# A change to a kernel

A Trainium2 kernel in Tile for eight cores. Each change is traced through the code before it is run; then its result is given, and at the end why.

## The inputs

From the reference program:

~~~python
D_MODEL = 1024
BATCH = 1
SEQ = 1024
DEPTH = 1
N_Q_HEADS = 16
N_KV_HEADS = 4
HEAD_DIM = 64
ROT_DIM = HEAD_DIM // 4
ROPE_THETA = 500000.0
WINDOW = 128
BLOCK = 128
CONV_DIM = D_MODEL
CONV_WIDTH = 31
D_FF = 4 * D_MODEL
N_BRANCH = 2
EPS = 1e-6
Q_W = N_Q_HEADS * HEAD_DIM
KV_W = N_KV_HEADS * HEAD_DIM
GATE_W = N_BRANCH * D_MODEL
IN_W = Q_W + 2 * KV_W + 2 * CONV_DIM + GATE_W
kernel_name = "hybrid_swa_sink_conformer_conv_gated_block"
_drawn_inputs = setup_float32
def setup_float32(seed: int = 0) -> dict:
    key = jax.random.key(0)
    ks = jax.random.split(key, 20)
    f32 = jnp.float32
    n = lambda k, shape, scale: jax.random.normal(k, shape, f32) * scale
    L = DEPTH
    return {
        "x": n(ks[0], (BATCH, SEQ, D_MODEL), 1.0),
        "norm1_g": 1.0 + n(ks[1], (L, D_MODEL), 0.02),
        "w_in": n(ks[2], (L, D_MODEL, IN_W), D_MODEL ** -0.5),
        "gate_b": n(ks[3], (L, GATE_W), 0.02),
        "q_norm_g": 1.0 + n(ks[4], (L, HEAD_DIM), 0.02),
        "k_norm_g": 1.0 + n(ks[5], (L, HEAD_DIM), 0.02),
        "sinks": n(ks[6], (L, N_Q_HEADS), 0.5),
        "w_attn_out": n(ks[7], (L, Q_W, D_MODEL), Q_W ** -0.5),
        "conv_w": n(ks[8], (L, CONV_WIDTH, CONV_DIM), CONV_WIDTH ** -0.5),
        "conv_b": n(ks[9], (L, CONV_DIM), 0.02),
        "conv_norm_g": 1.0 + n(ks[10], (L, CONV_DIM), 0.02),
        "conv_norm_b": n(ks[11], (L, CONV_DIM), 0.02),
        "w_conv_out": n(ks[12], (L, CONV_DIM, D_MODEL), CONV_DIM ** -0.5),
        "w_out": n(ks[13], (L, D_MODEL, D_MODEL), D_MODEL ** -0.5),
        "norm2_g": 1.0 + n(ks[14], (L, D_MODEL), 0.02),
        "w_up": n(ks[15], (L, D_MODEL, D_FF), D_MODEL ** -0.5),
        "w_down": n(ks[16], (L, D_FF, D_MODEL), D_FF ** -0.5),
    }
def setup_float32(seed=0):
    import zlib
    import numpy as np
    out = dict(_drawn_inputs(seed))
    spreads = {}
    factors = {'norm1_g': 6.23,
     'gate_b': 8.0,
     'q_norm_g': 8.0,
     'k_norm_g': 8.0,
     'sinks': 200.0,
     'conv_b': 15.528,
     'conv_norm_g': 79.833,
     'conv_norm_b': 76.433,
     'norm2_g': 8.784}
    for name, (base, spread) in spreads.items():
        noise = np.random.default_rng([zlib.crc32(name.encode()), seed]).standard_normal(out[name].shape)
        drawn = base * np.exp(spread * noise) if base else spread * noise
        out[name] = __import__('jax').numpy.asarray(drawn.astype(out[name].dtype))
    for name, factor in factors.items():
        out[name] = (out[name] * factor).astype(out[name].dtype)
    return out
def setup_inputs():
    return {k: jnp.asarray(v).astype(jnp.bfloat16) for k, v in setup_float32(0).items()}
~~~

## The kernel

This version passes the check below.

~~~python
import functools
import numpy as np
import concourse.bass as bass
from concourse import mybir
from concourse.libnrt import (
    TRN2_NUM_CORES_PER_NODE,
    PhysicalAddress,
    get_dma_mask_from_physical,
    logical_to_physical_core_id,
)
from concourse.kernels.custom_comms.operand import DstId, remote_transfer
NODE = TRN2_NUM_CORES_PER_NODE
ALU = mybir.AluOpType
ACTF = mybir.ActivationFunctionType
BF = mybir.dt.bfloat16
F32 = mybir.dt.float32
I32 = mybir.dt.int32
EPS = 1e-6
SYNC = mybir.DependencyInfo(mybir.DependencyClass.Sync, mybir.DependencyReason.DATA)
NEG = -1.0e30
RING = 9
CHUNKS = (256, 256, 256, 256)
ALL8 = ("core_a", "core_b", "hbm")
def input_shard_spec():
    return {
        "x": (None, ALL8, None),
        "w_up": (None, None, "hbm"),
        "w_down": (None, "hbm", None),
    }
@functools.cache
def phys_map(par):
    return {
        logical_to_physical_core_id(lg, par, trn_type="TRN2"): lg for lg in range(NODE)
    }
@functools.cache
def inv_map(par):
    return {v: k for k, v in phys_map(par).items()}
def low_engines(mask, n):
    got = [e for e in range(16) if mask >> e & 1][:n]
    assert len(got) == n
    return sum(1 << e for e in got)
@functools.cache
def route(par, phys, r, n):
    lg = phys_map(par)[phys]
    pd = inv_map(par)[lg - lg % 8 + r]
    return pd, low_engines(get_dma_mask_from_physical(phys, pd), n)
@functools.cache
def n_arms():
    same = all(
        phys_map(0)[p] == phys_map(1)[p]
        and all(route(0, p, r, 8) == route(1, p, r, 8) for r in range(8))
        for p in range(NODE)
    )
    return NODE if same else 4 * NODE
def send(tc, cc, sem, src, dst_of, rank_of, n, arrivals=None):
    for arm in tc.SwitchCoreId([mybir.EngineType.Pool], n=n_arms()):
        rank = arm.logical % 8
        pd, mask = route(arm.node_id_4 & 1, arm.pa.phys, rank_of(rank), n)
        pa = PhysicalAddress.from_phys(pd)
        cc.remote_dma_fused(
            [
                remote_transfer(
                    dst_ids=[DstId(rid=pa.rid, pnc=pa.pnc)],
                    dma_engine_mask=mask,
                    remote_sem=sem.sem,
                    src=src,
                    dst=dst_of(rank),
                )
            ]
        )
        if arrivals is not None and rank == 0:
            cc.wait_inc(sem, arrivals[0], acquire=arrivals[1])
def rope_table():
    inv = 1.0 / (np.float32(500000.0) ** (np.arange(0, 16, 2, dtype=np.float32) / 16))
    pos = np.arange(1024, dtype=np.float32)
    ang = (pos[:, None] * inv[None, :].astype(np.float32)).astype(np.float32)
    c, s = np.cos(ang), np.sin(ang)
    t = np.zeros((8, 128, 34), np.float32)
    t[:, :, 0:16] = np.concatenate([c, c], 1).reshape(8, 128, 16)
    t[:, :, 16:32] = np.concatenate([-s, s], 1).reshape(8, 128, 16)
    t[1:, :, 32] = 1.0
    t[0, :, 33] = NEG
    return t
def bc(ap, shape):
    return ap.to_broadcast(shape)
def kernel(tc, ins, outs):
    nc = tc.nc
    ET = mybir.EngineType
    with (
        tc.sbuf_pool(name="cst", bufs=1) as cst,
        tc.sbuf_pool(name="wts", bufs=1) as wts,
        tc.sbuf_pool(name="act", bufs=1) as act,
        tc.psum_pool(name="psp", bufs=1) as psp,
        tc.manual_schedule(engines={ET.PE, ET.Activation, ET.DVE, ET.Pool}),
    ):
        emit(tc, nc, ins, outs[0][0], cst, wts, act, psp)
def emit(tc, nc, ins, out, cst, wts, act, psp):
    V, S, G, T = nc.vector, nc.scalar, nc.gpsimd, nc.tensor
    w_in = ins["w_in"][0].rearrange("(k p) f -> p k f", p=128)
    LNEXP, EXPTANH = "natural_log_exp_and_others", "exp_and_others"
    S.preload_act_table_set(LNEXP)
    def ps_f32(name):
        return psp.tile([128, 512], F32, name=name, tag="b", bufs=6)
    def ps_tr(name):
        return psp.tile([128, 8, 128], BF, name=name, tag="t", bufs=2)
    def flat(ap):
        return ap.rearrange("p i n -> p (i n)")
    x_sb = act.tile([128, 1024], BF, name="x_sb")
    nc.sync.dma_start(out=x_sb[:], in_=ins["x"][0])
    cvec = cst.tile([8, 5, 128], BF, name="cvec")
    def vec(i, nm, eng=G):
        eng.dma_start(
            out=cvec[:, i, :], in_=ins[nm][0].rearrange("(t p) -> t p", p=128)
        )
    vec(0, "norm1_g", nc.scalar)
    cw = cst.tile([32, 1024], BF, name="cw")
    V.memset(cw[:], 0.0)
    nc.scalar.dma_start(out=cw[0:31, :], in_=ins["conv_w"][0])
    gqs = cst.tile([128, 64], BF, name="gqs")
    gks = cst.tile([128, 64], BF, name="gks")
    snk_b = cst.tile([128, 16], BF, name="snk_b")
    nc.scalar.dma_start(out=gks[:], in_=ins["k_norm_g"][0].partition_broadcast(128))
    ident = cst.tile([128, 128], BF, name="ident")
    warm = cst.tile([128, 128], BF, name="warm")
    V.memset(warm[:], 0.0)
    G.memset(ident[:], 1.0)
    G.affine_select(
        out=ident[:],
        in_=ident[:],
        compare_op=ALU.is_equal,
        fill=0.0,
        base=0,
        pattern=[[-1, 128]],
        channel_multiplier=1,
    )
    tab_d = nc.inline_tensor(rope_table(), name="rope_tab")
    tab = cst.tile([128, 34], F32, name="tab")
    pid = nc.gpsimd.partition_id()
    G.dma_start(
        out=tab[:],
        in_=tab_d[bass.ds(pid, 1), :, :].rearrange("a p f -> p (a f)"),
    )
    gbv = cst.tile([8, 128], BF, name="gbv")
    for b in range(2):
        G.dma_start(
            out=gbv[4 * b : 4 * b + 4, :],
            in_=ins["gate_b"][0, bass.ds(pid % 2 * 512 + b * 1024, 512)].rearrange(
                "(t p) -> t p", p=128
            ),
        )
    sp_id = nc.sync.partition_id()
    sp_half = sp_id % 2 * 512
    in_flight = []
    def later(out, in_):
        return lambda: nc.sync.dma_start(out=out, in_=in_)
    small = [later(gqs[:], ins["q_norm_g"][0].partition_broadcast(128))]
    small.append(later(snk_b[:], ins["sinks"][0].partition_broadcast(128)))
    for i, nm in enumerate(("norm2_g", "conv_b", "conv_norm_g", "conv_norm_b")):
        src = ins[nm][0].rearrange("(t p) -> t p", p=128)
        small.append(later(cvec[:, 1 + i, :], src))
    def queue(out, in_):
        d = nc.sync.dma_start(out=out, in_=in_)
        if len(in_flight) >= 3:
            tc.add_manual_dep(d.ins, in_flight[-3].ins.name, SYNC)
        in_flight.append(d)
        if len(in_flight) > 2 and small:
            small.pop(0)()
    def load(shape, name, src):
        w = wts.tile(shape, BF, name=name, tag="wa", bufs=RING)
        n = shape[1] // 2
        for a in range(2):
            queue(w[:, a * n : a * n + n, :], src[:, a * n : a * n + n, :])
        return w
    wg = []
    def load_gate(b, half):
        if not half:
            wg.append(
                wts.tile([128, 8, 512], BF, name=f"wg{b}", tag="wa", bufs=RING)
            )
        c0 = 3584 + b * 1024 + half * 256
        queue(
            wg[b][:, :, half * 256 : half * 256 + 256],
            w_in[:, :, bass.ds(sp_half + c0, 256)],
        )
    wkv = load([128, 8, 512], "wkv", w_in[:, :, 1024:1536])
    wq = [
        load([128, 8, 512], f"wq{j}", w_in[:, :, j * 512 : (j + 1) * 512])
        for j in range(2)
    ]
    load_gate(0, 0)
    wc = []
    for j in range(4):
        w = wts.tile([128, 8, 2, 256], BF, name=f"wc{j}", tag="wa", bufs=RING)
        for h in (1, 0):
            c0 = 1536 + h * 1024 + j * 256
            queue(w[:, :, h, :], w_in[:, :, c0 : c0 + 256])
        wc.append(w)
    for b, half in ((0, 1), (1, 0), (1, 1)):
        load_gate(b, half)
    mask = cst.tile([128, 256], F32, name="mask")
    G.memset(mask[:], 0.0)
    G.affine_select(
        out=mask[:, 0:128],
        in_=mask[:, 0:128],
        compare_op=ALU.is_ge,
        fill=NEG,
        base=-1,
        pattern=[[1, 128]],
        channel_multiplier=-1,
    )
    G.affine_select(
        out=mask[:, 128:256],
        in_=mask[:, 128:256],
        compare_op=ALU.is_ge,
        fill=NEG,
        base=0,
        pattern=[[-1, 128]],
        channel_multiplier=1,
    )
    ones_d = cst.tile([128, 128], BF, name="ones_d")
    G.memset(ones_d[:], 1.0 / 1024)
    epst = cst.tile([128, 1], F32, name="epst")
    V.memset(epst[:], EPS)
    def rsqrt(o, i):
        S.activation(o, i, ACTF.Ln, bias=epst[:])
        S.activation(o, o, ACTF.Exp, scale=-0.5)
    hrecv = act.tile([128, 8, 32], BF, name="hrecv")
    kvr = act.tile([128, 772], BF, name="kvr")
    hTp = act.tile([128, 8, 128], BF, name="hTp")
    tgR = act.tile([128, 2, 4, 128], BF, name="tgR")
    hpart = act.tile([128, 8, 128], BF, name="hpart")
    prec = [act.tile([128, 512], BF, name=f"prec{c}") for c in range(2)]
    allo = [act.tile([128, 8, n], BF, name=f"allo{c}") for c, n in enumerate(CHUNKS)]
    for c, a in enumerate(allo):
        eng = V if c % 2 else G
        eng.memset(flat(a[:]).bitcast(F32), 0.0)
    kvo = act.tile([128, 772], BF, name="kvo")
    vo = kvo[:, 512:772].rearrange("p (h d) -> p h d", h=4)
    vr = kvr[:, 512:772].rearrange("p (h d) -> p h d", h=4)
    G.memset(vo[:, :, 64:65], 1.0)
    glu = act.tile([128, 8, 164], BF, name="glu")
    G.memset(glu[:, :, 160:164], 0.0)
    with tc.collective(
        replica_groups=[list(range(8))],
        shared_outs=[hrecv[:], kvr[:], hpart[:], hTp[:], tgR[:]]
        + [p[:] for p in prec]
        + [a[:] for a in allo],
        sems=7 + len(CHUNKS),
    ) as cc:
        def pair(r):
            return r ^ 1
        def after(r):
            return (r + 1) % 8
        junk = act.tile([128, 1024], BF, name="n1_sq", tag="b2", bufs=3)
        ss1 = act.tile([128, 1], F32, name="ss1")
        rs1 = act.tile([128, 1], F32, name="rs1")
        S.activation(junk[:], x_sb[:], ACTF.Square, scale=1.0 / 32, accum_out=ss1[:])
        rsqrt(rs1[:], ss1[:])
        pw = psp.tile([128, 128], F32, name="pw", tag="t", bufs=2)
        def keep_warm(n):
            for _ in range(n):
                T.matmul(pw[:], lhsT=warm[:], rhs=warm[:], start=True, stop=True)
        keep_warm(32)
        ptc = psp.tile([128, 8, 128], BF, name="ptc", tag="b", bufs=6)
        T.transpose(ptc[:, 0, 0:8], cvec[:, 0, :], ident[0:8, 0:8])
        cv = cst.tile([128, 6, 8], F32, name="cv")
        h_bf = act.tile([128, 1024], BF, name="h_bf", tag="b2", bufs=3)
        V.tensor_scalar(h_bf[:], x_sb[:], rs1[:], None, op0=ALU.mult)
        V.tensor_copy(cv[:, 0, :], ptc[:, 0, 0:8])
        hT = act.tile([128, 8, 128], BF, name="hT")
        pts = [ps_tr("pt_h0"), ps_tr("pt_h1")]
        for k in (0, 1, 2, 5, 6, 7, 3, 4):
            T.transpose(
                pts[k // 5][:, k, :], h_bf[:, k * 128 : (k + 1) * 128], ident[:]
            )
        V.tensor_tensor(
            hT[:, 0:5], pts[0][:, 0:5], bc(cv[:, 0, 0:5].unsqueeze(2), [128, 5, 128]),
            op=ALU.mult,
        )
        for k in range(5, 8):
            S.mul(hT[:, k, :], pts[1][:, k, :], cv[:, 0, k : k + 1])
        send(tc, cc, cc.sems[0], hT[:], lambda r: hTp[:], pair, 16)
        ptw = ps_tr("ptw")
        for i in range(8):
            T.transpose(
                ptw[:, i, 0:32], cw[:, i * 128 : (i + 1) * 128], ident[0:32, 0:32]
            )
        wT = cst.tile([128, 8, 32], F32, name="wT")
        S.mul(wT[:], ptw[:, :, 0:32], 0.5)
        i4 = cst.tile([128, 32], BF, name="i4")
        with nc.allow_low_precision("0/1 sum"):
            V.tensor_reduce(
                out=i4[:],
                in_=ident[:].rearrange("p (t c) -> p c t", t=4),
                axis=mybir.AxisListType.X,
                op=ALU.add,
            )
        w4 = cst.tile([128, 8, 4, 8], F32, name="w4")
        for t in range(4):
            for q in range(4):
                V.tensor_copy(
                    w4[32 * t : 32 * t + 32, :, q, :],
                    wT[32 * q : 32 * q + 32, :, t:32:4],
                )
        d4 = wts.tile([128, 8, 32, 32], BF, name="d4", tag="d4")
        def taps(i, eng):
            eng.tensor_tensor(
                d4[:, i],
                bc(w4[:, i].rearrange("p q g -> p (q g)").unsqueeze(2), [128, 32, 32]),
                bc(i4[:].unsqueeze(1), [128, 32, 32]),
                op=ALU.mult,
            )
        for i in range(2, 5):
            taps(i, G)
        def proj(name, w):
            p = ps_f32(name)
            for k in range(8):
                T.matmul(
                    p[:],
                    lhsT=hT[:, k, :],
                    rhs=w[:, k, :],
                    start=(k == 0),
                    stop=(k == 7),
                )
            return p
        gqk = cst.tile([128, 20, 64], F32, name="gqk")
        V.tensor_copy(gqk[:, 16:20, :], bc(gks[:].unsqueeze(1), [128, 4, 64]))
        taps(0, V)
        V.tensor_scalar(
            gqk[:, 0:16, :],
            bc(gqs[:].unsqueeze(1), [128, 16, 64]),
            0.125,
            None,
            op0=ALU.mult,
        )
        pkv = proj("pkv", wkv)
        T.transpose(ptc[:, 5, 0:8], gbv[:], ident[0:8, 0:8])
        qkf = act.tile([128, 20, 64], F32, name="qkf", tag="w5", bufs=2)
        qks = act.tile([128, 20, 64], F32, name="qks", tag="w5", bufs=2)
        qkb = act.tile([128, 20, 64], BF, name="qkb", tag="c1")
        ssq = act.tile([128, 20], F32, name="ssq")
        rsq = act.tile([128, 20], F32, name="rsq")
        ra = act.tile([128, 20, 16], F32, name="ra")
        rb = act.tile([128, 20, 16], F32, name="rb")
        kd = act.tile([128, 4, 2, 64], BF, name="kd")
        qT = act.tile([128, 8, 128], BF, name="qT")
        def qk_sq(p, h0, n):
            hs = slice(h0, h0 + n)
            pv = p[:, 0 : n * 64].rearrange("p (h d) -> p h d", d=64)
            S.activation(qks[:, hs, :], pv, ACTF.Square, scale=0.125)
        def qk_rms(p, h0, n):
            hs = slice(h0, h0 + n)
            V.reduce_sum(out=ssq[:, hs], in_=qks[:, hs, :], axis=mybir.AxisListType.X)
            rsqrt(rsq[:, hs], ssq[:, hs])
        def qk_scale(p, h0, n):
            hs = slice(h0, h0 + n)
            pv = p[:, 0 : n * 64].rearrange("p (h d) -> p h d", d=64)
            V.tensor_tensor(
                qkf[:, hs, :], pv, bc(rsq[:, hs].unsqueeze(2), [128, n, 64]), op=ALU.mult
            )
        def qk_rope(h0, n, E):
            hs = slice(h0, h0 + n)
            E.tensor_tensor(
                ra[:, hs, :], qkf[:, hs, 0:16], gqk[:, hs, 0:16], op=ALU.mult
            )
            E.tensor_tensor(qkb[:, hs, :], qkf[:, hs, :], gqk[:, hs, :], op=ALU.mult)
            for a in range(2):
                E.tensor_tensor(
                    rb[:, hs, a * 8 : a * 8 + 8],
                    ra[:, hs, 8 - a * 8 : 16 - a * 8],
                    bc(tab[:, 16 + a * 8 : 24 + a * 8].unsqueeze(1), [128, n, 8]),
                    op=ALU.mult,
                )
            E.tensor_tensor(
                ra[:, hs, :],
                ra[:, hs, :],
                bc(tab[:, 0:16].unsqueeze(1), [128, n, 16]),
                op=ALU.mult,
            )
            E.tensor_tensor(qkb[:, hs, 0:16], ra[:, hs, :], rb[:, hs, :], op=ALU.add)
        qk_sq(pkv, 16, 4)
        qk_rms(pkv, 16, 4)
        V.tensor_scalar(cv[:, 5, :], ptc[:, 5, 0:8], 0.5, None, op0=ALU.mult)
        S.copy(vo[:, :, 0:64], pkv[:, 256:512].rearrange("p (h d) -> p h d", h=4))
        pq0 = proj("pq0", wq[0])
        pq1 = proj("pq1", wq[1])
        qk_sq(pq0, 0, 8)
        qk_scale(pkv, 16, 4)
        qk_rope(16, 4, V)
        for a in range(2):
            V.tensor_copy(kd[:, :, a, :], qkb[:, 16:20, :])
        qk_sq(pq1, 8, 8)
        qk_rms(pq0, 0, 8)
        pt = ps_tr("pt_k")
        for g in range(4):
            T.transpose(pt[:, g, :], kd[:, g].rearrange("p a d -> p (a d)"), ident[:])
        S.copy(kvo[:, 0:512], flat(pt[:, 0:4, :]))
        qk_rms(pq1, 8, 8)
        send(tc, cc, cc.sems[1], kvo[:], lambda r: kvr[:], after, 8)
        S.preload_act_table_set(EXPTANH)
        qk_scale(pq0, 0, 8)
        qk_scale(pq1, 8, 8)
        qk_rope(0, 8, V)
        qk_rope(8, 8, G)
        taps(5, G)
        taps(1, G)
        snk = cst.tile([128, 16], F32, name="snk")
        V.tensor_copy(snk[:], snk_b[:])
        V.tensor_scalar(
            mask[:, 0:128], mask[:, 0:128], tab[:, 33:34], None, op0=ALU.add
        )
        tgO = act.tile([128, 2, 4, 128], BF, name="tgO")
        tgP = act.tile([128, 2, 4, 128], BF, name="tgP", tag="c2")
        def gates_mm(b, src, name, p=None, tiles=range(4)):
            p = p or ps_f32(f"pgt{name}{b}")
            for i in tiles:
                for k in range(8):
                    T.matmul(
                        p[:, i * 128 : (i + 1) * 128],
                        lhsT=wg[b][:, k, i * 128 : (i + 1) * 128],
                        rhs=src[:, k, :],
                        start=(k == 0),
                        stop=(k == 7),
                    )
            return p
        def gates_act(b, p, dst, tiles=range(4)):
            for i in tiles:
                S.activation(
                    dst[:, b, i, :],
                    p[:, i * 128 : (i + 1) * 128],
                    ACTF.Tanh,
                    bias=cv[:, 5, 4 * b + i : 4 * b + i + 1],
                    scale=0.5,
                )
        hsend = act.tile([128, 8, 32], BF, name="hsend")
        x4 = act.tile([128, 8, 4, 160], BF, name="x4", tag="x4")
        def conv_mm(c, p=None, hs=(1, 0)):
            p = p or ps_f32(f"pc{c}")
            for h in hs:
                for i in range(2):
                    for k in range(8):
                        T.matmul(
                            p[:, h * 256 + i * 128 : h * 256 + (i + 1) * 128],
                            lhsT=wc[c][:, k, h, i * 128 : (i + 1) * 128],
                            rhs=hT[:, k, :],
                            start=(k == 0),
                            stop=(k == 7),
                        )
            return p
        def conv_sig(c, p):
            sg = act.tile([128, 256], F32, name=f"sg{c}", tag="f2", bufs=4)
            S.activation(sg[:], p[:, 256:512], ACTF.Tanh, scale=0.5)
            return sg
        def conv_glu(c, p, sg):
            V.scalar_tensor_tensor(
                glu[:, 2 * c : 2 * c + 2, 32:160],
                sg[:].rearrange("p (i n) -> p i n", i=2),
                1.0,
                p[:, 0:256].rearrange("p (i n) -> p i n", i=2),
                op0=ALU.add,
                op1=ALU.mult,
            )
        def spread(ts, lo, hi, third):
            for t in range(4):
                for q in range(4):
                    a, b = max(lo - t, 0), min(hi - t, 160)
                    (V.tensor_copy, V.tensor_copy, third[q], G.tensor_copy)[t](
                        x4[32 * t : 32 * t + 32, ts, q, a:b],
                        glu[32 * q : 32 * q + 32, ts, a + t : b + t],
                    )
        mx = act.tile([128, 16], F32, name="mx")
        ngm = act.tile([128, 16], F32, name="ngm")
        esk = act.tile([128, 16], F32, name="esk")
        den = act.tile([128, 16], F32, name="den")
        at = act.tile([128, 1024], BF, name="at", tag="b2", bufs=3)
        def scores_mm(g):
            pe, po = ps_f32(f"pse{g}"), ps_f32(f"pso{g}")
            for part, kk in ((1, kvo), (0, kvr)):
                for j in range(4):
                    h = 4 * g + j
                    rows = slice(64 * (j % 2), 64 * (j % 2) + 64)
                    p = po if j % 2 else pe
                    o = (j // 2) * 256 + part * 128
                    T.matmul(
                        p[:, o : o + 128],
                        lhsT=qT[rows, h // 2, :],
                        rhs=kk[rows, g * 128 : g * 128 + 128],
                        start=True,
                        stop=True,
                    )
            return pe, po
        def softmax(g, pe, po):
            sm, pb = softmax_v(g, pe, po)
            softmax_s(g, sm, pb)
            return pb
        def softmax_v(g, pe, po):
            gs = slice(4 * g, 4 * g + 4)
            sm = act.tile([128, 4, 256], F32, name=f"sm{g}", tag="sm", bufs=2)
            pb = act.tile([128, 4, 256], BF, name=f"pb{g}", tag="pb", bufs=2)
            for j in range(4):
                h = 4 * g + j
                p = po if j % 2 else pe
                o = (j // 2) * 256
                V.tensor_tensor_reduce(
                    sm[:, j, :],
                    p[:, o : o + 256],
                    mask[:],
                    1.0,
                    -3.0e38,
                    op0=ALU.add,
                    op1=ALU.max,
                    accum_out=mx[:, h : h + 1],
                )
            V.tensor_tensor(mx[:, gs], mx[:, gs], snk[:, gs], op=ALU.max)
            V.tensor_scalar(ngm[:, gs], mx[:, gs], -1.0, None, op0=ALU.mult)
            V.tensor_tensor(esk[:, gs], snk[:, gs], mx[:, gs], op=ALU.subtract)
            return sm, pb
        def softmax_s(g, sm, pb):
            gs = slice(4 * g, 4 * g + 4)
            for j in range(4):
                h = 4 * g + j
                S.activation(pb[:, j, :], sm[:, j, :], ACTF.Exp, bias=ngm[:, h : h + 1])
            S.activation(esk[:, gs], esk[:, gs], ACTF.Exp)
        def probs_t(g, pb):
            pt = ps_tr(f"pt_p{g}")
            for j in range(4):
                for b in range(2):
                    T.transpose(
                        pt[:, 2 * j + b, :], pb[:, j, b * 128 : b * 128 + 128], ident[:]
                    )
            pT = act.tile([128, 8, 128], BF, name=f"pT{g}", tag="pT", bufs=2)
            V.tensor_copy(pT[:], pt[:])
            return pT
        def pv_mm(g, pT):
            pv = ps_f32(f"pv{g}")
            pvv = pv[:, 0:260].rearrange("p (h d) -> p h d", h=4)
            for j in range(4):
                for b, vv in ((0, vr), (1, vo)):
                    T.matmul(
                        pvv[:, j, :],
                        lhsT=pT[:, 2 * j + b, :],
                        rhs=vv[:, g, :],
                        start=(b == 0),
                        stop=(b == 1),
                    )
            return pvv
        def pv_out(g, pvv):
            gs = slice(4 * g, 4 * g + 4)
            V.tensor_tensor(den[:, gs], pvv[:, :, 64], esk[:, gs], op=ALU.add)
            V.reciprocal(den[:, gs], den[:, gs])
            V.tensor_tensor(
                at[:, g * 256 : g * 256 + 256].rearrange("p (h d) -> p h d", h=4),
                pvv[:, :, 0:64],
                bc(den[:, gs].unsqueeze(2), [128, 4, 64]),
                op=ALU.mult,
            )
        atT = act.tile([128, 8, 128], BF, name="atT", tag="c1")
        def at_trans(half):
            pt = ps_tr(f"pt_a{half}")
            for k in range(4 * half, 4 * half + 4):
                T.transpose(pt[:, k, :], at[:, k * 128 : (k + 1) * 128], ident[:])
            hf = slice(4 * half, 4 * half + 4)
            V.tensor_copy(atT[:, hf, :], pt[:, hf, :])
        y_bf = act.tile([128, 8, 128], BF, name="y_bf", tag="c3")
        y2 = act.tile([128, 8, 128], BF, name="y2", tag="b2", bufs=3)
        def q_trans(h0):
            pt = ps_tr(f"pt_q{h0}")
            for j in range(4):
                T.transpose(
                    pt[:, j, :],
                    qkb[:, h0 + 2 * j : h0 + 2 * j + 2, :].rearrange("p h d -> p (h d)"),
                    ident[:],
                )
            V.tensor_copy(qT[:, h0 // 2 : h0 // 2 + 4, :], pt[:, 0:4, :])
        def conv_square(half):
            hf = slice(half * 4, half * 4 + 4)
            V.tensor_tensor(y2[:, hf], y_bf[:, hf], y_bf[:, hf], op=ALU.mult)
        def conv_evac(half, py):
            for ii in range(4):
                i = half * 4 + ii
                S.activation(
                    y_bf[:, i, :],
                    py[:, ii * 128 : ii * 128 + 128],
                    ACTF.Identity,
                    bias=cv[:, 2, i : i + 1],
                )
        def conv_half(half, py=None, tiles=range(4), between=None):
            py = py or ps_f32(f"py{half}")
            for ii in tiles:
                i = half * 4 + ii
                for tg in range(8):
                    for q in range(4):
                        T.matmul(
                            py[32 * q : 32 * q + 32, ii * 128 : ii * 128 + 128],
                            lhsT=d4[:, i, q * 8 + tg, :],
                            rhs=x4[:, i, q, 4 * tg + 2 : 4 * tg + 130],
                            start=(tg == 0),
                            stop=(tg == 7),
                            tile_position=(0, 32 * q),
                        )
                if between:
                    between(ii)
            return py
        mu = act.tile([128, 128], F32, name="mu")
        var = act.tile([128, 128], F32, name="var")
        rstd = act.tile([128, 128], F32, name="rstd")
        yn = act.tile([128, 8, 128], F32, name="yn", tag="w5", bufs=2)
        zh = act.tile([128, 8, 128], F32, name="zh", tag="w5", bufs=2)
        th = act.tile([128, 8, 128], BF, name="th", tag="b2", bufs=3)
        yc = act.tile([128, 8, 128], BF, name="yc")
        def ln_stats():
            pst = ps_f32("pst")
            for s, src in ((0, y_bf), (1, y2)):
                for i in range(8):
                    T.matmul(
                        pst[:, s * 128 : s * 128 + 128],
                        lhsT=ones_d[:],
                        rhs=src[:, i, :],
                        start=(i == 0),
                        stop=(i == 7),
                    )
            V.tensor_copy(mu[:], pst[:, 0:128])
            V.tensor_tensor(var[:], mu[:], mu[:], op=ALU.mult)
            V.tensor_tensor(var[:], pst[:, 128:256], var[:], op=ALU.subtract)
            V.tensor_scalar(var[:], var[:], 0.0, None, op0=ALU.max)
            rsqrt(rstd[:], var[:])
            for h, E in enumerate((V, G)):
                hf = slice(h * 4, h * 4 + 4)
                E.tensor_tensor(
                    yn[:, hf],
                    y_bf[:, hf],
                    bc(mu[:].unsqueeze(1), [128, 4, 128]),
                    op=ALU.subtract,
                )
        def ln_a(h):
            hf = slice(h * 4, h * 4 + 4)
            (V, G)[h].tensor_tensor(
                yn[:, hf], yn[:, hf], bc(rstd[:].unsqueeze(1), [128, 4, 128]), op=ALU.mult
            )
            for i in range(4 * h, 4 * h + 4):
                V.tensor_scalar(
                    zh[:, i, :],
                    yn[:, i, :],
                    cv[:, 3, i : i + 1],
                    cv[:, 4, i : i + 1],
                    op0=ALU.mult,
                    op1=ALU.add,
                )
            S.activation(th[:, hf], zh[:, hf], ACTF.Tanh)
        def ln_c(h):
            hf = slice(h * 4, h * 4 + 4)
            V.scalar_tensor_tensor(
                yc[:, hf], th[:, hf], 1.0, zh[:, hf], op0=ALU.add, op1=ALU.mult
            )
        cc.wait_inc(cc.sems[0], 16, acquire=[hTp[:]])
        pgo0 = gates_mm(0, hT, "o", tiles=range(2))
        pgp0 = gates_mm(0, hTp, "p", tiles=range(2))
        gates_act(0, pgo0, tgO, range(2))
        gates_act(0, pgp0, tgP, range(2))
        pc0 = conv_mm(0)
        sg = conv_sig(0, pc0)
        q_trans(0)
        conv_glu(0, pc0, sg)
        for i in range(1, 5):
            T.transpose(ptc[:, i, 0:8], cvec[:, i, :], ident[0:8, 0:8])
        V.tensor_copy(cv[:, 1:3, :], ptc[:, 1:3, 0:8])
        V.tensor_scalar(cv[:, 3:5, :], ptc[:, 3:5, 0:8], 0.5, None, op0=ALU.mult)
        cc.wait_inc(cc.sems[1], 8, acquire=[kvr[:]])
        s0 = scores_mm(0)
        b0 = softmax_v(0, *s0)
        s1 = scores_mm(1)
        pc1 = conv_mm(1)
        sg = conv_sig(1, pc1)
        softmax_s(0, *b0)
        conv_glu(1, pc1, sg)
        b1 = softmax_v(1, *s1)
        spread(slice(0, 4), 32, 164, [S.copy] * 2 + [G.tensor_copy] * 2)
        taps(6, G)
        pc2 = conv_mm(2)
        q_trans(8)
        pT0 = probs_t(0, b0[1])
        sg = conv_sig(2, pc2)
        softmax_s(1, *b1)
        conv_glu(2, pc2, sg)
        pc3 = conv_mm(3)
        sg = conv_sig(3, pc3)
        v0 = pv_mm(0, pT0)
        s2 = scores_mm(2)
        conv_glu(3, pc3, sg)
        V.tensor_copy(hsend[:], glu[:, :, 128:160])
        send(tc, cc, cc.sems[2], hsend[:], lambda r: hrecv[:], after, 8)
        spread(slice(4, 8), 32, 164, [S.copy] * 2 + [G.tensor_copy] * 2)
        pT1 = probs_t(1, b1[1])
        pgo0 = gates_mm(0, hT, "q", tiles=range(2, 4))
        pv_out(0, v0)
        gates_act(0, pgo0, tgO, range(2, 4))
        b2 = softmax_v(2, *s2)
        pgp0 = gates_mm(0, hTp, "r", tiles=range(2, 4))
        v1 = pv_mm(1, pT1)
        s3 = scores_mm(3)
        pgo1 = gates_mm(1, hT, "o", tiles=range(2))
        cc.wait_inc(cc.sems[2], 8, acquire=[hrecv[:]])
        V.tensor_scalar(glu[:, :, 0:32], hrecv[:], tab[:, 32:33], None, op0=ALU.mult)
        spread(slice(0, 8), 0, 32, [S.copy] * 4)
        softmax_s(2, *b2)
        pv_out(1, v1)
        gates_act(0, pgp0, tgP, range(2, 4))
        b3 = softmax_v(3, *s3)
        softmax_s(3, *b3)
        taps(7, V)
        def between(i):
            if i % 2:
                gates_mm(1, hT, "o", pgo1, range(2 + i // 2, 3 + i // 2))
        py0 = conv_half(0, between=between)
        conv_evac(0, py0)
        gates_act(1, pgo1, tgO)
        S.preload_act_table_set(LNEXP)
        pT2 = probs_t(2, b2[1])
        conv_square(0)
        py1 = conv_half(1, tiles=range(1))
        pgp1 = gates_mm(1, hTp, "p", tiles=range(1))
        conv_half(1, py1, tiles=range(1, 2))
        pT3 = probs_t(3, b3[1])
        v2 = pv_mm(2, pT2)
        pv_out(2, v2)
        conv_half(1, py1, tiles=range(2, 4))
        conv_evac(1, py1)
        v3 = pv_mm(3, pT3)
        pv_out(3, v3)
        conv_square(1)
        gates_mm(1, hTp, "p", pgp1, tiles=range(1, 2))
        at_trans(0)
        at_trans(1)
        ln_stats()
        gates_mm(1, hTp, "p", pgp1, tiles=range(2, 4))
        S.preload_act_table_set(EXPTANH)
        gates_act(1, pgp1, tgP)
        send(tc, cc, cc.sems[3], tgP[:], lambda r: tgR[:], pair, 16)
        ln_a(0)
        ln_a(1)
        ln_c(0)
        ln_c(1)
        def sq_w(nm):
            src = ins[nm][0].rearrange("(k p) f -> p k f", p=128)
            return [
                load([128, 8, 512], f"{nm}{j}", src[:, :, bass.ds(o, 512)])
                for j, o in enumerate((sp_half, 512 - sp_half))
            ]
        wao = sq_w("w_attn_out")
        wco = sq_w("w_conv_out")
        wo = []
        for j in range(2):
            w = wts.tile([128, 8, 512], BF, name=f"wo{j}", tag="wa", bufs=RING)
            for a, o in enumerate((sp_half, 512 - sp_half)):
                queue(
                    w[:, 4 * a : 4 * a + 4, :],
                    ins["w_out"][0][bass.ds(o, 512), j * 512 : j * 512 + 512].rearrange(
                        "(k p) f -> p k f", p=128
                    ),
                )
            wo.append(w)
        wu_src = ins["w_up"][0].rearrange("(k p) f -> p k f", p=128)
        wu = [
            load([128, 8, 512], f"wu{j}", wu_src[:, :, j * 512 : (j + 1) * 512])
            for j in range(4)
        ]
        wd_src = ins["w_down"][0].rearrange("(k p) f -> p k f", p=128)
        wd8 = wts.tile([128, 8, 1024], BF, name="wd8", tag="d4")
        for j in range(4):
            queue(wd8[:, 2 * j : 2 * j + 2, :], wd_src[:, 2 * j : 2 * j + 2, :])
        wdt = [
            load([128, 4, 1024], f"wd{j}", wd_src[:, 8 + 4 * j : 12 + 4 * j, :])
            for j in range(2)
        ]
        def wd_k(k, cs):
            if k >= 8:
                return wdt[k // 4 - 2][:, k % 4, cs]
            return wd8[:, k, cs]
        mrg = act.tile([128, 8, 128], BF, name="mrg", tag="b2", bufs=3)
        def branch_mm(br, j, p=None, tiles=range(4), ks=range(8)):
            w, src = ((wao, atT), (wco, yc))[br]
            p = p or ps_f32(f"pbr{br}{j}")
            for i in tiles:
                for k in ks:
                    T.matmul(
                        p[:, i * 128 : (i + 1) * 128],
                        lhsT=w[j][:, k, i * 128 : (i + 1) * 128],
                        rhs=src[:, k, :],
                        start=(k == 0),
                        stop=(k == 7),
                    )
            return p
        def branch_gate(br, j, p):
            mt = act.tile([128, 512], F32, name=f"m{br}{j}", tag="f2", bufs=4)
            V.scalar_tensor_tensor(
                mt[:],
                flat((tgR if j else tgO)[:, br]),
                1.0,
                p[:],
                op0=ALU.add,
                op1=ALU.mult,
            )
            return mt
        ma = [branch_gate(0, 0, branch_mm(0, 0))]
        cc.wait_inc(cc.sems[3], 16, acquire=[tgR[:]])
        ma.append(branch_gate(0, 1, branch_mm(0, 1)))
        pcs = [branch_mm(1, j, None, range(1), range(4)) for j in range(2)]
        for j in range(2):
            branch_mm(1, j, pcs[j], range(1), range(4, 8))
        for j in range(2):
            branch_mm(1, j, pcs[j], range(1, 4))
            mc = branch_gate(1, j, pcs[j])
            V.tensor_tensor(
                flat(mrg[:, 4 * j : 4 * j + 4, :]), ma[j][:], mc[:], op=ALU.add
            )
        x1 = act.tile([128, 1024], F32, name="x1", tag="w5", bufs=2)
        xb = act.tile([128, 1024], BF, name="xb", tag="b2", bufs=3)
        ss2 = act.tile([128, 2], F32, name="ss2")
        rs2 = act.tile([128, 1], F32, name="rs2")
        junk = act.tile([128, 1024], BF, name="junk2", tag="b2", bufs=3)
        hown = act.tile([128, 8, 128], BF, name="hown", tag="c2")
        po = [ps_f32(f"po{j}") for j in range(2)]
        for ks in (range(4), range(4, 8)):
            for j in range(2):
                for k in ks:
                    T.matmul(
                        po[j][:],
                        lhsT=mrg[:, k, :],
                        rhs=wo[j][:, k, :],
                        start=(k == 0),
                        stop=(k == 7),
                    )
        for j in range(2):
            cs = slice(j * 512, j * 512 + 512)
            hf = slice(4 * j, 4 * j + 4)
            pt = ps_tr(f"pt_hn{j}")
            V.scalar_tensor_tensor(
                xb[:, cs], po[j][:], 0.5, x_sb[:, cs], op0=ALU.mult, op1=ALU.add
            )
            for k in range(4 * j, 4 * j + 4):
                T.transpose(pt[:, k, :], xb[:, k * 128 : (k + 1) * 128], ident[:])
            if j == 0:
                for k in range(4):
                    S.mul(hown[:, k, :], pt[:, k, :], cv[:, 1, k : k + 1])
            else:
                V.tensor_tensor(
                    hown[:, hf, :],
                    pt[:, hf, :],
                    bc(cv[:, 1, hf].unsqueeze(2), [128, 4, 128]),
                    op=ALU.mult,
                )
        send(tc, cc, cc.sems[4], hown[:], lambda r: hpart[:], pair, 16)
        for j in range(2):
            cs = slice(j * 512, j * 512 + 512)
            V.scalar_tensor_tensor(
                x1[:, cs], po[j][:], 0.5, x_sb[:, cs], op0=ALU.mult, op1=ALU.add
            )
            S.activation(
                junk[:, cs],
                x1[:, cs],
                ACTF.Square,
                scale=1.0 / 32,
                accum_out=ss2[:, j : j + 1],
            )
        V.tensor_tensor(rs2[:], ss2[:, 0:1], ss2[:, 1:2], op=ALU.add)
        V.tensor_scalar(rs2[:], rs2[:], EPS, None, op0=ALU.add)
        V.reciprocal(rs2[:], rs2[:])
        u_all = act.tile([128, 2, 16, 128], BF, name="u_all", tag="x4")
        def up_mm(p, j, i, ks, hh):
            for k in ks:
                T.matmul(
                    p[:, i * 128 : (i + 1) * 128],
                    lhsT=wu[j][:, k, i * 128 : (i + 1) * 128],
                    rhs=hh[:, k, :],
                    start=(k == 0),
                    stop=(k == 7),
                )
        for ui, hh in enumerate((hown, hpart)):
            if ui == 1:
                cc.wait_inc(cc.sems[4], 16, acquire=[hpart[:]])
                ps = [None] * 4
            else:
                ps = [ps_f32(f"pu0{j}") for j in range(4)]
                for ks in (range(4), range(4, 8)):
                    for j in range(4):
                        up_mm(ps[j], j, 0, ks, hh)
            for j in range(4):
                p = ps[j] or ps_f32(f"pu1{j}")
                for i in range(1 - ui, 4):
                    up_mm(p, j, i, range(8), hh)
                ur = act.tile([128, 512], F32, name=f"ur{ui}{j}", tag="f2", bufs=4)
                S.activation(ur[:], p[:], ACTF.Relu)
                V.tensor_tensor(
                    flat(u_all[:, ui, 4 * j : 4 * j + 4, :]), ur[:], p[:], op=ALU.mult
                )
        psend = act.tile([128, 2, 512], BF, name="psend", tag="c3")
        for c in range(2):
            p = ps_f32(f"pdp{c}")
            for k in range(16):
                T.matmul(
                    p[:],
                    lhsT=u_all[:, 1, k, :],
                    rhs=wd_k(k, slice(c * 512, c * 512 + 512)),
                    start=(k == 0),
                    stop=(k == 15),
                )
            V.tensor_copy(psend[:, c, :], p[:])
            send(
                tc,
                cc,
                cc.sems[5 + c],
                psend[:, c, :],
                lambda r, c=c: prec[c][:],
                pair,
                16,
            )
        outv = out.rearrange("(r p) c -> p r c", p=128)
        c0 = 0
        for c, n in enumerate(CHUNKS):
            cs = slice(c0, c0 + n)
            p = ps_f32(f"pdo{c}")
            for k in range(16):
                T.matmul(
                    p[:, 0:n],
                    lhsT=u_all[:, 0, k, :],
                    rhs=wd_k(k, cs),
                    start=(k == 0),
                    stop=(k == 15),
                )
            if c0 % 512 == 0:
                h = c0 // 512
                cc.wait_inc(cc.sems[5 + h], 16, acquire=[prec[h][:]])
                c2 = slice(c0, c0 + 512)
                V.scalar_tensor_tensor(
                    x1[:, c2], prec[h][:], rs2[:], x1[:, c2], op0=ALU.mult, op1=ALU.add
                )
            o = act.tile([128, n], BF, name=f"o{c}")
            V.scalar_tensor_tensor(
                o[:], p[:, 0:n], rs2[:], x1[:, cs], op0=ALU.mult, op1=ALU.add
            )
            send(
                tc,
                cc,
                cc.sems[7 + c],
                o[:],
                lambda r, c=c: allo[c][:, r, :],
                lambda r: 0,
                8,
                arrivals=(64, [allo[c][:]]),
            )
            with tc.If(sp_id == 0):
                nc.sync.dma_start(out=outv[:, :, cs], in_=allo[c][:])
            c0 += n
~~~

## The check

Each version is built for the chip and then run in the instruction-level simulator with its race detector on. The run must end, and the outputs must be finite and agree with the reference within bounds. A version can fail by a data race, a semaphore race, a deadlock, NaN or inf, wrong values, a read of memory that it has not written, or a refusal by the build. The simulator fills memory that was never written with NaN and refuses most reads of bytes that still belong to an earlier tile. Tile gives a tile its slot at its first write; tiles of one tag take their slots in the order in which the code first writes them, while other ready work may be reordered; a deadlock over slots is found when the kernel is built.

## Change 1, to the kernel above

~~~diff
--- before.py
+++ after.py
@@ -19,6 +19,7 @@
 SYNC = mybir.DependencyInfo(mybir.DependencyClass.Sync, mybir.DependencyReason.DATA)
 NEG = -1.0e30
 RING = 9
+NARROW = (16, 17, 18)
 CHUNKS = (256, 256, 256, 256)
 ALL8 = ("core_a", "core_b", "hbm")
 def input_shard_spec():
@@ -160,8 +161,9 @@
         small.append(later(cvec[:, 1 + i, :], src))
     def queue(out, in_):
         d = nc.sync.dma_start(out=out, in_=in_)
-        if len(in_flight) >= 3:
-            tc.add_manual_dep(d.ins, in_flight[-3].ins.name, SYNC)
+        depth = 2 if len(in_flight) in NARROW else 3
+        if len(in_flight) >= depth:
+            tc.add_manual_dep(d.ins, in_flight[-depth].ins.name, SYNC)
         in_flight.append(d)
         if len(in_flight) > 2 and small:
             small.pop(0)()
@@ -605,7 +607,8 @@
         var = act.tile([128, 128], F32, name="var")
         rstd = act.tile([128, 128], F32, name="rstd")
         yn = act.tile([128, 8, 128], F32, name="yn", tag="w5", bufs=2)
-        zh = act.tile([128, 8, 128], F32, name="zh", tag="w5", bufs=2)
+        yr = act.tile([128, 8, 128], BF, name="yr")
+        zh = act.tile([128, 8, 128], BF, name="zh")
         th = act.tile([128, 8, 128], BF, name="th", tag="b2", bufs=3)
         yc = act.tile([128, 8, 128], BF, name="yc")
         def ln_stats():
@@ -634,13 +637,13 @@
                 )
         def ln_a(h):
             hf = slice(h * 4, h * 4 + 4)
-            (V, G)[h].tensor_tensor(
-                yn[:, hf], yn[:, hf], bc(rstd[:].unsqueeze(1), [128, 4, 128]), op=ALU.mult
+            V.tensor_tensor(
+                yr[:, hf], yn[:, hf], bc(rstd[:].unsqueeze(1), [128, 4, 128]), op=ALU.mult
             )
             for i in range(4 * h, 4 * h + 4):
                 V.tensor_scalar(
                     zh[:, i, :],
-                    yn[:, i, :],
+                    yr[:, i, :],
                     cv[:, 3, i : i + 1],
                     cv[:, 4, i : i + 1],
                     op0=ALU.mult,
@@ -659,10 +662,10 @@
         gates_act(0, pgp0, tgP, range(2))
         pc0 = conv_mm(0)
         sg = conv_sig(0, pc0)
+        for i in range(1, 5):
+            T.transpose(ptc[:, i, 0:8], cvec[:, i, :], ident[0:8, 0:8])
         q_trans(0)
         conv_glu(0, pc0, sg)
-        for i in range(1, 5):
-            T.transpose(ptc[:, i, 0:8], cvec[:, i, :], ident[0:8, 0:8])
         V.tensor_copy(cv[:, 1:3, :], ptc[:, 1:3, 0:8])
         V.tensor_scalar(cv[:, 3:5, :], ptc[:, 3:5, 0:8], 0.5, None, op0=ALU.mult)
         cc.wait_inc(cc.sems[1], 8, acquire=[kvr[:]])
@@ -694,24 +697,23 @@
         pgo0 = gates_mm(0, hT, "q", tiles=range(2, 4))
         pv_out(0, v0)
         gates_act(0, pgo0, tgO, range(2, 4))
-        b2 = softmax_v(2, *s2)
         pgp0 = gates_mm(0, hTp, "r", tiles=range(2, 4))
         v1 = pv_mm(1, pT1)
-        s3 = scores_mm(3)
         pgo1 = gates_mm(1, hT, "o", tiles=range(2))
         cc.wait_inc(cc.sems[2], 8, acquire=[hrecv[:]])
         V.tensor_scalar(glu[:, :, 0:32], hrecv[:], tab[:, 32:33], None, op0=ALU.mult)
         spread(slice(0, 8), 0, 32, [S.copy] * 4)
+        b2 = softmax_v(2, *s2)
+        gates_act(0, pgp0, tgP, range(2, 4))
         softmax_s(2, *b2)
         pv_out(1, v1)
-        gates_act(0, pgp0, tgP, range(2, 4))
+        gates_mm(1, hT, "o", pgo1, range(2, 4))
+        py0 = conv_half(0, tiles=range(1))
+        s3 = scores_mm(3)
         b3 = softmax_v(3, *s3)
         softmax_s(3, *b3)
         taps(7, V)
-        def between(i):
-            if i % 2:
-                gates_mm(1, hT, "o", pgo1, range(2 + i // 2, 3 + i // 2))
-        py0 = conv_half(0, between=between)
+        conv_half(0, py0, range(1, 4))
         conv_evac(0, py0)
         gates_act(1, pgo1, tgO)
         S.preload_act_table_set(LNEXP)
@@ -734,10 +736,10 @@
         ln_stats()
         gates_mm(1, hTp, "p", pgp1, tiles=range(2, 4))
         S.preload_act_table_set(EXPTANH)
+        ln_a(0)
+        ln_a(1)
         gates_act(1, pgp1, tgP)
         send(tc, cc, cc.sems[3], tgP[:], lambda r: tgR[:], pair, 16)
-        ln_a(0)
-        ln_a(1)
         ln_c(0)
         ln_c(1)
         def sq_w(nm):
@@ -801,14 +803,16 @@
                 op1=ALU.mult,
             )
             return mt
-        ma = [branch_gate(0, 0, branch_mm(0, 0))]
-        cc.wait_inc(cc.sems[3], 16, acquire=[tgR[:]])
-        ma.append(branch_gate(0, 1, branch_mm(0, 1)))
+        pas = [branch_mm(0, j) for j in range(2)]
+        ma = [branch_gate(0, 0, pas[0])]
         pcs = [branch_mm(1, j, None, range(1), range(4)) for j in range(2)]
         for j in range(2):
             branch_mm(1, j, pcs[j], range(1), range(4, 8))
+        cc.wait_inc(cc.sems[3], 16, acquire=[tgR[:]])
         for j in range(2):
             branch_mm(1, j, pcs[j], range(1, 4))
+            if j:
+                ma.append(branch_gate(0, 1, pas[1]))
             mc = branch_gate(1, j, pcs[j])
             V.tensor_tensor(
                 flat(mrg[:, 4 * j : 4 * j + 4, :]), ma[j][:], mc[:], op=ALU.add
@@ -880,13 +884,13 @@
                 cc.wait_inc(cc.sems[4], 16, acquire=[hpart[:]])
                 ps = [None] * 4
             else:
-                ps = [ps_f32(f"pu0{j}") for j in range(4)]
+                ps = [ps_f32(f"pu0{j}") for j in range(3)] + [None]
                 for ks in (range(4), range(4, 8)):
-                    for j in range(4):
+                    for j in range(3):
                         up_mm(ps[j], j, 0, ks, hh)
             for j in range(4):
                 p = ps[j] or ps_f32(f"pu1{j}")
-                for i in range(1 - ui, 4):
+                for i in range(1 if ps[j] else 0, 4):
                     up_mm(p, j, i, range(8), hh)
                 ur = act.tile([128, 512], F32, name=f"ur{ui}{j}", tag="f2", bufs=4)
                 S.activation(ur[:], p[:], ACTF.Relu)
~~~

### Trace

**Step 1: the hunks.**
1. `NARROW = (16, 17, 18)`: a new constant.
2. `queue`: loads 16 to 18 depend on the load two back instead of three back.
3. `zh` leaves tag `w5`, becomes bf16 and has its own slot. `yr` is a new bf16 tile.
4. `ln_a`: VectorE does both halves' multiply into `yr`, and `zh` is made from `yr`.
5. The `ptc` transposes 1 to 4 move before `q_trans(0)` (PSUM tag `b`).
6. `softmax_v(2)`, `scores_mm(3)`, `gates_act`, the gate tiles 2 and 3 and the first tile of `conv_half(0)` are reordered (tags `b`, `sm`, `pb`).
7. `ln_a` moves before `gates_act(1, pgp1, tgP)` and its send.
8. `pas` holds both branch-0 accumulators. The wait on `sems[3]` and the second gate move later (tags `b`, `f2`).
9. `up_mm` pre-starts three banks instead of four.

**Step 2: the load queue.** The loads count as `wkv` 0-1, `wq` 2-5, a gate half 6, `wc` 7-14, gate halves 15-17, and the first half of `wao0` 18. Load 16 now follows 14, 17 follows 15 and 18 follows 16. Each edge points back to a load already issued, so the edges form no cycle among themselves. `len(in_flight) >= depth` guards the index.

**Step 3: the layer norm's bytes.** Does every reader of `yr` have a writer? `ln_a(h)` writes `yr[:, hf]`, four groups of 128 columns, and then reads `yr[:, i, :]` for i = 4h to 4h+3, the same groups. `yn[:, 4:8]` is still written by Pool in `ln_stats`; VectorE reads it later, a cross-engine dependency that Tile orders. The operands are all in SBUF, so they are legal. Rounding `yr` and `zh` to bf16 adds relative errors of a few parts in a thousand, on values that end in bf16 `yc` anyway; `yn` and the statistics stay fp32.

**Step 4: the `ptc` move.** Columns 1 to 4 of `ptc` are written before `q_trans(0)` and read by the `cv` copies after `conv_glu(0, ...)`. The writer still precedes the reader, and the tile is still released by the second copy. Nothing is lost.

**Step 5: tag `b` through the reordered middle, six slots.** After `s2` the six are `pso1`, `pc2`, `pc3`, `v0`, `pse2`, `pso2`. The later release of `pse2`/`pso2` is the worry.
- `pgtq0`, `pgtr0` and `v1` can follow `pso1`, `pc2` and `pc3`, freed by `softmax_v(1)` and by `conv_glu` 2 and 3.
- `pgo1` can follow `v0`, freed by `pv_out(0, v0)`.
- `py0` can take `pgtq0`'s slot, freed by `gates_act(0, pgo0, tgO, range(2, 4))`, or one from `softmax_v(2)`.
- `s3` takes two more. `softmax_v(2)` stands earlier on VectorE than anything needing `s3`, and it depends only on `s2`, the mask and the halo.

The first tile of `py0` needs `spread(slice(0, 8), 0, 32, ...)` and `taps(0, V)`, both earlier. The halo comes from `hsend`, sent before any of this, so no core waits on its own later work. `sm2`/`sm3` and `pb2`/`pb3` reuse slots freed by `softmax_s` 0/1 and `probs_t` 0/1, all earlier. There is no cycle.

**Step 6: accumulation in `py0` and `pgo1`.** Tile 0 of `py0` completes tg 0 to 7 before `s3`, and tiles 1 to 3 restart at `tg == 0`. The Trainium skill's PSUM page says a first matmul clears the bank's bits but not its data, so finished columns survive. `pgo1` tiles 2 and 3 also run as whole groups.

**Step 7: the moved gates and send.** On ScalarE the tanh of `ln_a` now precedes `gates_act(1, pgp1, tgP)`. Its inputs come from VectorE, which waits for nothing the send does. `tgR` is read only in `branch_gate(0, 1, ...)` and `branch_gate(1, 1, ...)`, both after `cc.wait_inc(cc.sems[3], 16, acquire=[tgR[:]])`. The early `branch_gate(0, 0, ...)` reads `tgO`. Tag `f2` takes `m00`, `m10`, `m01`, `m11`: exactly four.

**Step 8: the up projection.** For ui = 0, j = 0 to 2 start with tile 0 done and run i = 1 to 3; j = 3 gets a tile and runs 0 to 3. For ui = 1 all run 0 to 3. Live banks are `po0`, `po1` and up to four `pu`, which fits six. The name `pu13` is now given twice; no printed line shows a rule about repeated names.

**Step 9: SBUF bytes per partition.** The two new tiles cost 2048 + 2048, while `w5` keeps two slots of 5120 bytes because `qkf` and `qks` set that size. Is there room?
- `wts`: 9 × 8192 + 16384 = 90112.
- `cst`: `cvec` 1280, `cw` 2048, `gqs`/`gks`/`snk_b` 288, `ident`/`warm` 512, `tab` 136, `gbv` 256, `mask` 1024, `ones_d` 256, `epst` 4, `cv` 192, `wT` 1024, `i4` 64, `w4` 1024, `gqk` 5120, `snk` 64: 13292.
- `act`, communication: `x_sb` 2048, `hrecv` 512, `kvr`/`kvo` 3088, `hTp`/`tgR`/`hpart` 6144, `prec` 2048, `allo` 16384: 30224.
- `act`, next: `glu` 2624, `b2` 6144, `hT` 2048, `w5` 10240, `c1` 2560, `ssq`/`rsq` 160, `ra`/`rb` 2560, `kd` 1024, `qT` 2048, `tgO` 2048, `c2` 2048, `hsend` 512: 34016.
- `act`, rest before the change: `x4` 10240, `f2` 8192, `mx` to `den` 256, `sm` 8192, `pb` 4096, `pT` 4096, `c3` 2048, `mu`/`var`/`rstd` 1536, `yc` 2048, `o0` to `o3` 2048, four small statistics 20: 42772.

The old total is 90112 + 13292 + 107012 = 210416. The new total is 214512.

**Step 10: against the limit.** The Trainium skill's SBUF page gives 224 KiB less 16 KiB of DMA descriptor scratch, about 208 KiB or 212992 bytes. Pool-issued DMAs such as `G.dma_start(out=tab[:], ...)` use that scratch. The old kernel has 2576 bytes to spare; the new one is 1520 over before padding. Could the `o` tiles share one slot? That saves 1536 and leaves 16 bytes, but padding to 32 bytes costs more: `kvr` and `kvo` alone add 24 each. Tiles on few partitions still reserve all 128. `RING = 9` and the many shared 2 KiB tags fit a limit of this size.

**Step 11: forecast.** The orders, waits and banks close. The one fault is space: `yr` and `zh` add 4096 bytes where about 2.5 KiB remain, which would be met at the build on every schedule. The doubt is whether the builder's exact limit is the stated 208 KiB. The likely result is a refusal for lack of SBUF.

Verdict before the run: the build refuses it (chance of passing: 36 in 100).

### Result

The version was refused by the build.

~~~text
ValueError: Not enough space for pool "act" with 108.6875 kb per partition, max_allocated=0 in MemoryType.SB. There was 106.8125 kb per partition left
Pool allocated at kernel.py:118
~~~

## Trying a fix

Steps 9 to 11 found this: pool "act" wants 108.6875 kb and 106.8125 kb remain, so 1920 bytes are missing. The line that took `zh` out of tag "w5" costs 2048. Restoring only its tag frees them, with `zh` still bf16 and lifetimes as before.

~~~diff
--- before.py
+++ after.py
@@ -609,5 +609,5 @@
         yn = act.tile([128, 8, 128], F32, name="yn", tag="w5", bufs=2)
         yr = act.tile([128, 8, 128], BF, name="yr")
-        zh = act.tile([128, 8, 128], BF, name="zh")
+        zh = act.tile([128, 8, 128], BF, name="zh", tag="w5", bufs=2)
         th = act.tile([128, 8, 128], BF, name="th", tag="b2", bufs=3)
         yc = act.tile([128, 8, 128], BF, name="yc")
~~~

Pool "act" falls to 106.6875 kb, 0.125 kb under the space left. `zh` fits the 5120-byte slots of "w5", after `qkf`, `qks` and `yn`; `x1` comes after both are read, as in the passing kernel. The refusal hid the rest: the repeated name `pu13`, the reordered banks and the bf16 rounding under a large `conv_norm_g`. The banks close on recount, so the rounding and the name are the main doubts. Chance of passing: 84 in 100.

The patched version passed the check.

The run confirms that restoring `zh` to "w5" makes pool "act" fit and that nothing hidden behind the refusal fails the check; the patched version was not run on a chip. The patch cures the fault. It gives up only a separate slot for `zh`, which stays bf16. Tagging `yr` as "w5" instead would free the same 2048 bytes. No reordered hunk was tested alone.

## Why change 1 failed

The rule is that a pool must fit in what the earlier pools leave. It comes from the message, and the SBUF page's figure of about 208 KiB agrees closely. Before the change `zh` cost nothing of its own, because it lay in a "w5" slot that `qkf` and `qks` already size at 5120 bytes. With each tile padded to 32 bytes, `act` then held 107200 bytes, which fitted.

On a chip. The build refuses this version, so no program exists and nothing reaches a chip.

The trace in hindsight. Steps 9 and 10 decided it: 4096 new bytes against a small remainder.

Step 10, "The old kernel has 2576 bytes to spare": with padding and the message's limit it had 2176, so step 11's "about 2.5 KiB remain" is 2.125 KiB. Step 5, "depends only on `s2`, the mask and the halo": `softmax_v` reads no halo and does read `snk`; the halo copy merely stands before it on VectorE.

Two open doubts are settled. Padding adds 188 bytes to the trace's sum for `act`, and 107012 + 188 + 4096 gives exactly the message's total, with the four `o` tiles counted as separate slots. The limit lies near 208 KiB: padded `wts` and `cst` plus the reported remainder make 212832 bytes, 160 below 212992; no printed line accounts for those 160. The patched version keeps the repeated name `pu13`, so that is accepted.

To carry over. When a change gives a tile its own slot in a nearly full SBUF pool, add up its slots in bytes, each tag's largest tile padded to 32 and taken `bufs` times, and count a tile's removal from a shared tag as a saving only if that tile sets the slot's size.
